# A change to a kernel

A Trainium2 kernel in raw Bass. Each change is traced through the code before it is run; then its result is given, and at the end why.

## The inputs

From the reference program:

~~~python
D_MODEL = 2048
BATCH = 1
SEQ = 256
DEPTH = 1
CHUNK = 64
D_MIX = D_MODEL
D_LRU = D_MIX // 2
D_POOL = D_MIX - D_LRU
LRU_HEADS = 16
LRU_HEAD_DIM = D_LRU // LRU_HEADS
CONV_WIDTH = 4
LRU_C = 8.0
POOL_WINDOWS = (2, 4, 8, 16)
POOL_GROUPS = len(POOL_WINDOWS)
POOL_GROUP_DIM = D_POOL // POOL_GROUPS
D_FF = ((8 * D_MODEL + 3 * 256 - 1) // (3 * 256)) * 256
N_MOD = 6
EPS = 1e-6
RET_HEADS = 4
RET_HEAD_DIM = 256
RET_WIDTH = RET_HEADS * RET_HEAD_DIM
RET_CHUNK = 128
RET_ROPE_THETA = 10000.0
MOBA_HEADS = 8
MOBA_HEAD_DIM = 128
MOBA_WIDTH = MOBA_HEADS * MOBA_HEAD_DIM
MOBA_BLOCK = 256
MOBA_TOPK = 3
MOBA_Q_CHUNK = 64
ROPE_THETA = 500000.0
ROT_DIM = MOBA_HEAD_DIM // 4
D_FF_2 = 5632
CONV_WIDTH_2 = 3
IN_SIZES = (RET_WIDTH, RET_WIDTH, RET_WIDTH, RET_WIDTH,
            MOBA_WIDTH, MOBA_WIDTH, MOBA_WIDTH,
            D_MODEL, D_MODEL)
IN_TOTAL = sum(IN_SIZES)
_drawn_inputs = setup_inputs
def setup_inputs(seed=0):
    out = dict(first_inputs(seed))
    for name, value in second_inputs(seed + 1).items():
        if name != "x":
            out[name + "_2"] = value
    return out
def setup_inputs(seed=0):
    import zlib
    import numpy as np
    out = dict(_drawn_inputs(seed))
    spreads = {}
    factors = {'g_norm_mix': 3.073,
     'b_conv': 3.804,
     'b_rg_a': 8.0,
     'b_rg_i': 8.0,
     'g_norm_ffn': 3.075,
     'ret_norm_w_2': 3.356,
     'conv_b_2': 8.0}
    for name, (base, spread) in spreads.items():
        noise = np.random.default_rng([zlib.crc32(name.encode()), seed]).standard_normal(out[name].shape)
        drawn = base * np.exp(spread * noise) if base else spread * noise
        out[name] = __import__('jax').numpy.asarray(drawn.astype(out[name].dtype))
    for name, factor in factors.items():
        out[name] = (out[name] * factor).astype(out[name].dtype)
    return out
~~~

## The kernel

This version passes the check below. Parts that the changes do not touch are left out, as marked.

~~~python
from contextlib import ExitStack
import concourse.bass as bass
import concourse.mybir as mybir
import numpy as np
F32 = mybir.dt.float32
F32R = mybir.dt.float32r
ACT = mybir.ActivationFunctionType
ALU = mybir.AluOpType
AX = mybir.AxisListType
P = 128
T = 256
D = 2048
DB = D // P
SLAB = 256
CHUNKS = 4
KT = DB // CHUNKS
RAW = 8
RING = 4
EPS = 1e-6
D_LRU = D // 2
LRU_HEAD = 64
LB = D_LRU // P
# ... lines 23 to 27 left out
N_MOD = 6
FFN_GROUPS = (8, 8, 6)
RET_HEADS, RET_DIM, RET_THETA = 4, 256, 10000.0
MOBA_HEADS, MOBA_DIM, MOBA_THETA = 8, 128, 500000.0
ROT = MOBA_DIM // 4
CONV_2 = 3
BIG = 3.0e38
IN_SLABS = (2 * D_LRU + D_LRU) // SLAB
OUT_SLABS = D // SLAB
IN2_SLABS = (4 * 1024 + 3 * 1024 + 2 * D) // SLAB
ADA_COLS = 1024
ADA_PARTS = N_MOD * D // ADA_COLS
ADA_FIRST = ADA_PARTS - 1
RIDE_PARTS = range(ADA_FIRST, ADA_PARTS)
ADA_ORDER = (2, 0, 3, 1, 4, 5, 8, 6, 9, 7, 10, 11)
# ... lines 43 to 67 stand in the diff
PARAMS = {}
# ... lines 69 to 80 left out
        self.base, self.done = 0, 0
# ... lines 82 to 84 left out
    def enter(self, i, per):
        self.outer, self.per = self.base + self.done, per
        self.base, self.done = self.outer + i * per, 0
    def leave(self, turns):
        assert self.done == self.per, (self.done, self.per)
        self.base, self.done = self.outer + turns * self.per, 0
def build(nc, dram, out):
    ctx = ExitStack()
    def at(name, shape, offset, dt=F32):
        return nc.alloc_sbuf_tensor_at(name, shape, dt, offset=offset)
# ... lines 95 to 101 left out
    H_AT = place(DB * 2 * T * 4)
    h_s = at("h_s", [P, DB, 2, T], H_AT, F32R)
    MID = place(DB * 2 * T * 4)
# ... lines 105 to 107 left out
    val = at("val", [P, 2, 2, T], val_at)
    val4 = at("val4", [P, 4, T], val_at)
    par = at("par", [P, N_PARAMS], place(N_PARAMS * 4))
    mod = at("mod", [P, N_MOD * DB], place(N_MOD * DB * 4))
    ident = at("ident", [P, P], place(P * 4))
    ones = at("ones", [P, P], place(P * 4))
    gain = at("gain", [P, DB], place(DB * 4))
# ... lines 115 to 132 left out
    F = place(0)
    mid_s = at("mid_s", [P, DB, 2, T], MID, F32R)
# ... lines 135 to 146 left out
    ride_2 = at("ride_2", [P, 2, 2, ADA_COLS], MID + 16384)
# ... lines 148 to 156 stand in the diff
    lru_t = at("lru_t", [P, LB, T], F + 28672)
    xc = at("xc", [P, LB, T], F + 36960)
# ... lines 159 to 180 left out
    def col(name, k=0, n=1):
        a = PARAMS[name][0] + k
        return par[:, a:a + n]
    ps = ctx.enter_context(nc.psum_tensor("ps", [P, 2, 2, 512], F32))
    pm = [ctx.enter_context(nc.psum_tensor(f"pm{k}", [P, 512], F32)) for k in range(4)]
# ... lines 186 to 193 left out
        slot, turn = LATE_SLOTS[(piece - first_late) % 4], (piece - first_late) // 4
# ... lines 195 to 197 left out
    def add_slot(j):
        if j < OUT_ADDS:
            slot = j % OUT_ADD_RING
            return add_out[:, slot, :], slot, j // OUT_ADD_RING + 1
# ... lines 202 to 210 stand in the diff
    hi_ready = sem("hi_ready")
    lo_ready = sem("lo_ready")
    chunk_used = sem("chunk_used")
    low_copied = sem("low_copied")
    evacuated = sem("evacuated")
# ... lines 216 to 225 left out
    ada_added = sem("ada_added")
# ... lines 227 to 231 left out
    ada_multiplied = sem("ada_multiplied")
    row_copied = sem("row_copied")
    ada_turned = sem("ada_turned")
    mod_ready = sem("mod_ready")
# ... lines 236 to 245 left out
    norm_t = sem("norm_t")
    norm_hi = sem("norm_hi")
    h_ready = sem("h_ready")
# ... lines 249 to 266 left out
    act_done = sem("act_done")
# ... lines 268 to 300 left out
    S_FFN = S_OUT + OUT_SLABS
    FFN_SPAN = sum(2 * n + OUT_SLABS for n in FFN_GROUPS)
    S_IN2 = S_FFN + FFN_SPAN
    S_MERGE = S_IN2 + IN2_SLABS
    S_OUT2 = S_MERGE + OUT_SLABS
    S_FFN2 = S_OUT2 + OUT_SLABS
    S_END = S_FFN2 + FFN_SPAN
    def groups(first):
        S, pairs = first, 0
# ... lines 310 to 314 left out
        for first in (S_FFN, S_FFN2):
# ... lines 316 to 319 left out
    block = ctx.enter_context(nc.Block())
    @block.sync
    def _(sp):
        sp.dma_start(par[:, :], dram["params"]).then_inc(params_loaded, 16)
        def load(pair, c, src, kt=KT):
            if not (isinstance(pair, int) and pair == 0):
                sp.wait_ge(lo_ready, 2 * CHUNKS * pair + c - RAW + 1)
            sp.dma_start(raw[:, c, 0:kt, :].rearrange("p k n -> p (k n)"), src).then_inc(raw_loaded[c], 16)
# ... lines 328 to 330 left out
        def load_ada(slot, n, i):
            part = ADA_ORDER[n]
            src = dram["w_ada"][2 * i * P:2 * i * P + 2 * P, part * ADA_COLS:(part + 1) * ADA_COLS]
            sp.dma_start(ada_slot(slot), src.rearrange("(k p) n -> p k n", p=P)).then_inc(ada_loaded[slot], 16)
        for piece in range(EARLY * PIECES):
            if piece >= EARLY_RING:
                sp.wait_ge(ada_multiplied, piece - EARLY_RING + 1)
# ... lines 338 to 345 stand in the diff
                    slot, _, free = ada_place(piece)
                    if free > 0:
                        sp.wait_ge(ada_multiplied, free)
                    else:
# ... lines 350 to 356 stand in the diff
                    where, slot, _ = add_slot(j)
# ... lines 358 to 369 stand in the diff
            if G < 2 * HALF_CHUNKS:
                slab, c = _early(G)
                load(G // (2 * CHUNKS), G % (2 * CHUNKS), dram["w_in"][slab, c])
                continue
            S, c = G // CHUNKS, G % CHUNKS
            if S < S_OUT:
# ... lines 376 to 398 stand in the diff
        with sp.Fori(0, OUT_SLABS // 2) as i:
            for c in range(2 * CHUNKS):
                w = (dram["w_ret_up_2"], dram["w_moba_up_2"])[c // 2 % 2]
                load(i + S_MERGE // 2, c, chunk(w, i * 2 + c // CHUNKS, c % 2))
# ... lines 403 to 409 stand in the diff
              .then_inc(stored, 16)
        sp.wait_ge(stored, 16 * len(OUT_BLOCKS))
    @block.gpsimd
    def _(pool):
        pool.memset(ones[:, :], 1.0).then_inc(constants, 1)
# ... lines 415 to 422 left out
        pool.wait_ge(chunk_used, 4)
        pool.dma_start(ident[:, :], dram["ident"]).then_inc(ident_loaded, 16)
        for w, sb in ((dram["w_rg_a"], rg_a), (dram["w_rg_i"], rg_i)):
            for k in range(2):
                pool.dma_start(sb[64 * k:64 * k + 64, :, 64 * k:64 * k + 64], w[k].rearrange("h i j -> i h j"))\
# ... lines 428 to 434 stand in the diff
        pool.dma_start(cmask[:, :], dram["cmask"]).then_inc(tables_loaded, 16)
        half = ROT // 2
        for j in range(8):
# ... lines 438 to 440 left out
            pair = qk_m[0:ROT, 2 * (j % 4):2 * (j % 4) + 2, j // 4, :]
# ... lines 442 to 444 left out
    def _(pe):
        def slab(S, s, acts, kt=KT, guard=None, tok=False, rides=False, after=None):
            if not (isinstance(S, int) and S < 2):
                pe.wait_ge(evacuated, evac_count_of(S) - 1)
            for c in range(CHUNKS):
                if guard is not None:
                    guard(c)
                multiply(CHUNKS * S + c, c, s, acts, c * kt, kt, c == 0, c == CHUNKS - 1, tok)
                if rides:
                    ride_along(CHUNKS * S + c)
                if after is not None:
                    after(c)
        def multiply(G, slot, s, acts, k0, kt, first, last, tok=False, ready=None):
# ... lines 458 to 477 left out
        offset = [HALF_SLABS]
        def evac_count_of(S):
            return S + offset[0]
        def multiply_ada(piece):
            n, i = piece // PIECES, piece % PIECES
            slot, times, _ = ada_place(piece)
            if i == 0 and n >= 2:
                pe.wait_ge(mod_ready, n - 1)
            pe.wait_ge(ada_loaded[slot], 16 * times)
            src = ada_slot(slot)
            for e in range(2):
                k = 2 * i + e
# ... lines 490 to 496 stand in the diff
            for j in range(4):
                mm = pe.matmul(pm[2 + n % 2][:, 2 * j:2 * j + 2], row[:, j * P:(j + 1) * P], sel[:, :],
# ... lines 499 to 511 stand in the diff
                if at == G:
                    multiply_ada(EARLY * PIECES + r)
            for n, at in LAST_RIDE.items():
                if at + (1 if n == 3 else 2) == G:
                    turn_ada(n)
            for n, at in LAST_ADD.items():
                if at + 2 == G:
                    turn_sums(n)
# ... lines 520 to 527 left out
        def closing(S, s, acts, kt, n, turn):
            pe.wait_ge(evacuated, evac_count_of(S) - 1)
            for c in range(CHUNKS):
                G = CHUNKS * S + c
# ... lines 532 to 562 left out
        def normed(k, n=None):
            def guard(c):
                if n is not None and c == 2:
                    sum_squares(n)
                pe.wait_ge(h_ready, DB * k + KT * (c + 1))
            return guard
# ... lines 569 to 571 left out
        for piece in range(EARLY * PIECES):
# ... lines 573 to 599 left out
        def half_slab(E, after=None):
# ... lines 601 to 607 left out
        for E in range(HALF_SLABS):
# ... lines 609 to 621 left out
            pe.wait_ge(pool_ready if c < 2 else y_ready, 2 * (c % 2 + 1))
# ... lines 623 to 651 stand in the diff
                with pe.Fori(1, OUT_SLABS // 2 - ends) as i:
# ... lines 653 to 729 left out
        pe.wait_ge(ret_ready, RET_HEADS)
# ... lines 731 to 740 stand in the diff
            slab(S_OUT2 + q, q, h_s, guard=merged if q == 0 else None)
# ... lines 742 to 744 left out
        ffn(S_FFN2, 3, 4, mid_s, h_s, n_in=3)
    @block.scalar
    def _(act):
        def convert(pair, s, c, kt=KT):
            G = 2 * CHUNKS * pair + CHUNKS * s + c
            act.wait_ge(raw_loaded[CHUNKS * s + c], 16 * (pair + 1))
            if not (isinstance(pair, int) and G < RING):
                act.wait_ge(chunk_used, G - RING + 1)
            act.activation(split[:, c, 0:kt, 0, :], raw[:, CHUNKS * s + c, 0:kt, :], ACT.Copy).then_inc(hi_ready, 1)
        def copy_low(E, s, used):
            act.wait_ge(chunk_used, used)
            if not (isinstance(E, int) and E < 2):
                act.wait_ge(evacuated, E - 1)
            act.activation(low[:, s, :, :], ps[:, s, :, T:2 * T], ACT.Copy).then_inc(low_copied, 1)
        offset = [HALF_SLABS]
        def turn(pair, s, mid=None, kt_next=KT, closes=False):
            for c in range(CHUNKS):
                if s == 0:
                    convert(pair, 1, c, kt_next)
                elif not (closes and c == CHUNKS - 1):
                    convert(pair + 1, 0, c, kt_next)
                if mid is not None:
                    mid(c)
            S = 2 * pair + s
# ... lines 769 to 775 stand in the diff
        def copy_rides(G):
# ... lines 777 to 803 left out
        def norm_block(k, shift, b):
# ... lines 805 to 813 stand in the diff
        for j in range(OUT_SLABS):
# ... lines 815 to 829 left out
        def half_turn(E, mid=None):
            for c in range(2):
                G = 2 * E + c
# ... lines 833 to 843 left out
        for E in range(HALF_SLABS):
# ... lines 845 to 904 left out
        for q in range(OUT_SLABS):
            def mid(c):
                if c == 0 and q >= 1:
                    square(1, q - 1)
                copy_rides(CHUNKS * (S_OUT + q) + c)
# ... lines 910 to 923 stand in the diff
                            act.activation(conv_o[:, 0, :, :], conv_o[:, 0, :, :], ACT.Silu).then_inc(act_done, 1)
                        if mid is not None:
                            mid(2 * i + 1, c)
                    turn(pair, 0, mid=mid and (lambda c: mid(2 * i, c)))
# ... lines 928 to 945 stand in the diff
                    hidden_pair(i)
# ... lines 947 to 956 left out
                        def mid(c):
                            if c == 0 and q >= 1:
                                square(n_sq, q - 1, pre)
# ... lines 960 to 1010 left out
        for q in range(IN2_SLABS):
            turn((S_IN2 + q) // 2, q % 2, mid=second_mid(q))
            if 24 <= q < 28:
                act.wait_ge(qkv_stored, q + 1)
                act.activation(g_r[:, 2 * (q - 24):2 * (q - 24) + 2, :], g_r[:, 2 * (q - 24):2 * (q - 24) + 2, :],
                               ACT.Silu).then_inc(act_done, 1)
# ... lines 1017 to 1023 stand in the diff
            for c in range(CHUNKS):
                if s == 0:
                    convert(pair, 1, c)
# ... lines 1027 to 1037 stand in the diff
        square(3, OUT_SLABS - 1, pre_2)
        ffn(S_FFN2, 4)
    @block.vector
    def _(dve):
        steps = Steps()
        def own(ins):
            ins.then_inc(dve_step, 1)
            dve.wait_ge(dve_step, steps.next())
        def convert(pair, s, c, kt=KT):
            G = 2 * CHUNKS * pair + CHUNKS * s + c
            dve.wait_ge(hi_ready, G + 1)
            dve.tensor_tensor(split[:, c, 0:kt, 1, :], raw[:, CHUNKS * s + c, 0:kt, :],
                              split[:, c, 0:kt, 0, :].bitcast(F32), ALU.subtract).then_inc(lo_ready, 1)
        unsplit = [0]
        def evacuate(E, s, dst, scale=None, plus=None):
# ... lines 1053 to 1059 left out
            else:
# ... lines 1061 to 1064 left out
                else:
                    ins = dve.tensor_tensor(dst, both, scale[:, :].unsqueeze(1).to_broadcast([P, 2, T]), ALU.mult)
# ... lines 1067 to 1073 stand in the diff
                else:
# ... lines 1075 to 1081 stand in the diff
            dve.tensor_tensor(mod[:, part * 8:part * 8 + 8].rearrange("p (h j) -> p h j", h=2),
                              pm[2 + n % 2][:, 0:8].rearrange("p (j h) -> p h j", h=2),
                              col("b_ada", part * 8, 8).rearrange("p (h j) -> p h j", h=2), ALU.add).then_inc(mod_ready, 1)
# ... lines 1085 to 1094 stand in the diff
                        dve.scalar_tensor_tensor(out=sums, in0=piece, scalar=c_act[:, k:k + 1], in1=sums,
                                                 op0=ALU.mult, op1=ALU.add).then_inc(ada_added, 1)
# ... lines 1097 to 1105 stand in the diff
                    finish_ada(n)
            add_rides(G)
# ... lines 1108 to 1132 left out
        def closing_rms(n, turn, between=lambda: None):
# ... lines 1134 to 1152 left out
        def inv_rms(n):
# ... lines 1154 to 1160 stand in the diff
        def norm_low(k, shift, b):
            dve.wait_ge(norm_hi, DB * k + b + 1)
            dve.scalar_tensor_tensor(out=h_s[:, b, 1, :], in0=scaled(k, b),
                                     scalar=mod[:, shift * DB + b:shift * DB + b + 1],
                                     in1=h_s[:, b, 0, :].bitcast(F32), op0=ALU.add, op1=ALU.subtract).then_inc(h_ready, 1)
        def norm(k, shift, blocks, after=lambda b: None):
            for b in blocks:
                norm_scaled(k, b).then_inc(norm_t, 1)
                if b > blocks[0]:
                    norm_low(k, shift, b - 1)
                    after(b - 1)
            norm_low(k, shift, blocks[-1])
            after(blocks[-1])
            dve.wait_ge(h_ready, DB * k + blocks[-1] + 1)
# ... lines 1175 to 1207 left out
        own(dve.scalar_tensor_tensor(out=lam_p[:, :], in0=lam_p[:, :], scalar=1.0, in1=lam_z[:, :],
                                     op0=ALU.add, op1=ALU.mult))
        own(dve.tensor_scalar(lam_e[:, :], lam, 0.0, None, ALU.min))
        own(dve.scalar_tensor_tensor(out=lam_z[:, :], in0=lam_p[:, :], scalar=-2.0, in1=lam_e[:, :],
                                     op0=ALU.mult, op1=ALU.add))
        own(dve.tensor_scalar(lam_8[:, :], lam_z[:, :], LRU_C, None, ALU.mult))
        dve.tensor_scalar(lam_n8[:, :], lam_z[:, :], -LRU_C, None, ALU.mult).then_inc(lam_ready, 1)
        def modulated_gain(scale, name, first, n):
            own(dve.scalar_tensor_tensor(out=gain[:, first:first + n], in0=mod[:, scale * DB + first:scale * DB + first + n],
                                         scalar=1.0, in1=col(name, first, n), op0=ALU.add, op1=ALU.mult))
# ... lines 1218 to 1238 left out
        for E in range(HALF_SLABS):
# ... lines 1240 to 1373 left out
        def residual_turn(S, k, gate, n_norm, pair, s, kt_next=KT, mid=None, last=False, pre=None):
# ... lines 1375 to 1410 left out
            def mid(c):
                if c == 0 and q == 0:
                    y_low(3)
                finish_rides(CHUNKS * (S_OUT + q) + c)
            return mid
        dve.wait_ge(mod_ready, 6)
        dve.wait_ge(x_loaded, 32)
# ... lines 1418 to 1427 stand in the diff
                tap = CONV_2 - 1 - j
                for b in range(2):
                    src = up_pad[:, s, b, tap:tap + T]
                    k = i * 2 + (base + b)
                    w = par[:, bass.ds(k + (PARAMS["conv_w_2"][0] + tap * 2 * FB), 1)]
                    dst = conv_o[:, s, b, :]
# ... lines 1434 to 1436 left out
                    else:
                        ins = dve.scalar_tensor_tensor(out=dst, in0=src, scalar=w, in1=dst, op0=ALU.mult, op1=ALU.add)
# ... lines 1439 to 1444 stand in the diff
                h0 = (first == S_FFN2) * (FB // 2) + pairs
                def hidden_pair(i, kt_next=KT, mid=None):
                    pair = i + gu // 2
# ... lines 1448 to 1457 left out
                def hidden(i, h):
                    if first == S_FFN:
                        a, b = val[:, 0, :, :], val[:, 1, :, :]
                    else:
                        a, b = conv_o[:, 0, :, :], conv_o[:, 1, :, :]
                    dve.wait_ge(act_done, h + 1 + act_before)
                    hid = (lambda part: mid_s[:, 2 * i:2 * i + 2, part, :]) if isinstance(i, int) else \
                        (lambda part: mid_s[:, bass.ds(i * 2, 2), part, :])
                    dve.tensor_tensor(hid(0), a, b, ALU.mult)
                    own(dve.tensor_tensor(b, a, b, ALU.mult))
                    dve.tensor_tensor(hid(1), b, hid(0).bitcast(F32), ALU.subtract).then_inc(mid_ready, 1)
# ... lines 1469 to 1486 stand in the diff
                        if c == 3:
                            inverse(3)
                    done = 1
                    hidden_pair(0, mid=mid)
                per = 1 if first == S_FFN else 2 * (CONV_2 - 1) + 4
                with dve.Fori(done, n - 1) as i:
                    steps.enter(i - done, per)
# ... lines 1494 to 1505 stand in the diff
                                if gate is None:
                                    dve.tensor_tensor(xs, xs, val[:, s, b, :], ALU.add)
                                else:
# ... lines 1509 to 1520 stand in the diff
                dve.scalar_tensor_tensor(out=x_t[:, b, :], in0=x_t[:, b, :], scalar=col("g_norm_final", b),
# ... lines 1522 to 1640 left out
        for m in range(OUT_SLABS):
            pair, s = (S_MERGE + m) // 2, m % 2
            for c in range(CHUNKS):
# ... lines 1644 to 1647 left out
                if c == 1:
                    if m == 0:
# ... lines 1650 to 1664 stand in the diff
            residual_turn(S_OUT2 + q, q, None, 3, (S_OUT2 + q) // 2, q % 2, pre=(3, mid_s, col("ffn_norm_w_2", 0, DB)))
        ffn(S_FFN2, 4, None, mid_s=h_s)
        closing_rms(4, 1, lambda: own(gained(OUT_SLABS - 1)))
        for at, n in OUT_BLOCKS:
# ... lines 1669 to 1671 left out
def chunked(w, kt=KT, order=None):
# ... lines 1673 to 1720 left out
        at = 0
# ... lines 1722 to 1730 left out
    dram = {k[3:]: nc.dram_tensor(k, v.shape, F32, kind="ExternalInput").ap() for k, v in arrays.items()}
# ... lines 1732 to 1735 left out
~~~

## The check

Each version is built for the chip and then run in the instruction-level simulator with its race detector on. The run must end, and the outputs must be finite and agree with the reference within bounds. A version can fail by a data race, a semaphore race, a deadlock, NaN or inf, wrong values, a read of memory that it has not written, or a refusal by the build. The simulator fills memory that was never written with NaN and refuses most reads of bytes that still belong to an earlier tile. The race detector takes semaphore waits and drains, with what follows from them, as order. Queue order serves between TensorE's matmuls and transposes, except in the row-tile case below; on another engine it does not order a compute instruction's write after an earlier compute instruction's read, whatever the distance. It also counts as data races, when nothing orders them, two engines on one PSUM bank and 32-partition quadrant, reads included; two matmuls from different row tiles of one tiling mode into one bank and quadrant; and two Pool instructions in which different Q7 cores both read or both write the same 16 partitions, the cores being counted from each operand's start partition. A wait on an engine's compute instruction covers its earlier compute instructions. Most reads of SBUF or PSUM bytes last written under another tensor's name are refused, padding included.

## Change 1, to the kernel above

~~~diff
--- before.py
+++ after.py
@@ -43,25 +43,33 @@
 PIECES = DB // 2
 EARLY = 2
 EARLY_RING = 4
-LATE_SLOTS = (4, 5, 0, 1)
+LATE_SLOTS = (0, 1, 4, 5)
 HALF_SLABS = 8
 HALF_CHUNKS = 2 * HALF_SLABS
-TENSOR_PARTS = 8
-OUT_ADDS = 2 * DB
+TENSOR_PARTS = 6
+TENSOR_LAST = 6
+TENSOR_PIECES = TENSOR_PARTS * PIECES + TENSOR_LAST
+SUMS = [(n, k) for n in range(TENSOR_PARTS, ADA_PARTS) for k in range(2 * TENSOR_LAST if n == TENSOR_PARTS else 0, DB)]
+OUT_ADDS = 28
 OUT_ADD_RING, FFN_ADD_RING = 6, 4
 def _early(G):
     half, r = divmod(G, HALF_CHUNKS)
     return r // 2, 2 * half + r % 2
 def _rides():
     at = [1, 1, 3, 3, 5, 5, 6, 6, 8, 8, 10, 10, 12, 12, 13, 13]
-    at += [HALF_CHUNKS + (r | 1) for r in range((TENSOR_PARTS - 4) * PIECES)]
+    at += [HALF_CHUNKS + 1 + 3 * (r // 2) for r in range(TENSOR_PIECES - 4 * PIECES)]
     return at
 RIDE_AT = _rides()
-X_AGAIN = RIDE_AT[-3] + RAW
-LAST_RIDE = {n: RIDE_AT[PIECES * (n - EARLY) + PIECES - 1] for n in range(EARLY, TENSOR_PARTS)}
-ADD_AT = [50 + 26 * j // 32 for j in range(OUT_ADDS)] + [CHUNKS * 22 + j for j in range(2 * DB)]
-LAST_ADD = {n: ADD_AT[DB * (n - TENSOR_PARTS) + DB - 1] for n in range(TENSOR_PARTS, ADA_PARTS)}
-RIDE_SLABS = (LAST_ADD[ADA_PARTS - 1] + 3) // CHUNKS + 1
+X_AGAIN = RIDE_AT[-1] + RAW + 1
+LAST_RIDE = {n: RIDE_AT[min(PIECES * (n - EARLY + 1), len(RIDE_AT)) - 1] for n in range(EARLY, TENSOR_PARTS + 1)}
+IN_SLABS_1, FFN_HALF = IN_SLABS + OUT_SLABS, 2 * FFN_GROUPS[0]
+PASS = CHUNKS * IN_SLABS_1
+PASS_CHUNKS = 2 * FFN_HALF
+DOWN_0 = PASS + 2 * PASS_CHUNKS
+ADD_AT = [50 + 27 * j // OUT_ADDS for j in range(OUT_ADDS)]
+ADD_AT += [PASS + 1 + j + j // 12 for j in range(24)]
+ADD_AT += [PASS + PASS_CHUNKS + 4 + 3 * j for j in range(9)] + [DOWN_0 + j for j in range(23)]
+LAST_ADD = {n: max(at for at, (m, _) in zip(ADD_AT, SUMS) if m == n) for n in range(TENSOR_PARTS, ADA_PARTS)}
 IN_ORDER = [*range(0, 4), *range(8, 12), *range(4, 8)]
 IN2_ORDER = [*range(16, 28), *range(0, 16), *range(28, 44)]
 V_SLABS = [*range(8, 12), *range(20, 24)]
@@ -148,9 +156,10 @@
     pool_x = at("pool_x", [P, 4, 2, WPAD + T], F + 16384)
     row = at("row", [P, 512], F + 25088)
     add_out = at("add_out", [P, OUT_ADD_RING, ADA_COLS], H_AT)
-    acc_out = at("acc_out", [P, 2, ADA_COLS], H_AT + 24576)
     add_ffn = at("add_ffn", [P, FFN_ADD_RING, ADA_COLS], F)
-    acc_ffn = at("acc_ffn", [P, 2, ADA_COLS], F + 16384)
+    acc_ada = at("acc_ada", [P, 2, ADA_COLS], F + 16384)
+    part_f = at("part_f", [P, FFN_GROUPS[0], 2, 2, T], MID)
+    down_0 = at("down_0", [P, DB, T], F + 24576)
     w_pool = at("w_pool_sb", [P, 4, 2, 256], MID + 8192)
     PAD = CONV - 1
     xr_pad = at("xr_pad", [P, LB, PAD + T], F + 28672)
@@ -202,9 +211,11 @@
         slot = (j - OUT_ADDS) % FFN_ADD_RING
         return add_ffn[:, slot, :], slot, len(range(slot, OUT_ADDS, OUT_ADD_RING)) + (j - OUT_ADDS) // FFN_ADD_RING + 1
     def ada_sums(n):
-        return (acc_out if n < 10 else acc_ffn)[:, n % 2, :]
+        return acc_ada[:, n % 2, :]
+    def sums_done(n):
+        return sum(m <= n for m, _ in SUMS)
     def scaled(k, b):
-        return xc[:, b % LB, :] if k == 0 else val4[:, b % 4, :]
+        return xc[:, b % LB, :] if k == 0 or b >= LB else val4[:, b % 4, :]
     def sem(name):
         return ctx.enter_context(nc.semaphore(name))
     raw_loaded = [sem(f"raw_loaded{k}") for k in range(RAW)]
@@ -338,8 +349,7 @@
             load_ada(piece % EARLY_RING, piece // PIECES, piece % PIECES)
             if piece in (10, 12):
                 load(0, piece // 2 - 5, dram["w_in"][0, piece // 2 - 5])
-        done_pairs = -(-(RIDE_SLABS * CHUNKS + RAW) // (2 * CHUNKS))
-        for G in range(2, done_pairs * 2 * CHUNKS):
+        for G in range(2, DOWN_0 + CHUNKS * OUT_SLABS):
             for r, at in enumerate(RIDE_AT):
                 if at + min(RAW, 3 + at // 2) == G:
                     piece = EARLY * PIECES + r
@@ -350,7 +360,7 @@
                         sp.wait_ge(norm_t, DB)
                     load_ada(slot, piece // PIECES, piece % PIECES)
             if G == X_AGAIN:
-                sp.wait_ge(ada_multiplied, TENSOR_PARTS * PIECES - 2)
+                sp.wait_ge(ada_multiplied, TENSOR_PIECES - 2)
                 sp.dma_start(x_t[:, :, :], dram["x_fm"].rearrange("(b p) t -> p b t", p=P)).then_inc(x_loaded, 16)
             for j, at in enumerate(ADD_AT):
                 if at == G - RAW:
@@ -358,12 +368,12 @@
                     if j == 0:
                         sp.wait_ge(chunk_used, CHUNKS * S_OUT)
                     elif j == OUT_ADDS:
-                        sp.wait_ge(ada_multiplied, TENSOR_PARTS * PIECES)
+                        sp.wait_ge(ada_multiplied, TENSOR_PIECES)
                     if OUT_ADD_RING <= j < OUT_ADDS:
                         sp.wait_ge(ada_added, j - OUT_ADD_RING + 1)
                     elif j >= OUT_ADDS + FFN_ADD_RING:
                         sp.wait_ge(ada_added, j - FFN_ADD_RING + 1)
-                    part, k = ADA_ORDER[TENSOR_PARTS + j // DB], j % DB
+                    part, k = ADA_ORDER[SUMS[j][0]], SUMS[j][1]
                     src = dram["w_ada"][k * P:(k + 1) * P, part * ADA_COLS:(part + 1) * ADA_COLS] if part < ADA_FIRST \
                         else dram["w_ada_late"][k * P:(k + 1) * P, part - ADA_FIRST]
                     sp.dma_start(where, src).then_inc(add_loaded[slot], 16)
@@ -376,23 +386,24 @@
                 src = dram["w_in"][S, c]
             elif S < S_FFN:
                 src = dram["w_out"][S - S_OUT, c]
+            elif G < DOWN_0:
+                half, r = divmod(G - PASS, PASS_CHUNKS)
+                e, c = divmod(r, 2) if half or r >= CHUNKS else (r % 2, r // 2)
+                src = (dram["w_ffn_gate"], dram["w_ffn_up"])[e % 2][e // 2, 2 * half + c]
             else:
-                s, i = S % 2, (S - S_FFN) // 2
-                if i == 0:
-                    s, c = G % 2, (G - CHUNKS * S_FFN) // 2
-                src = (dram["w_ffn_gate"], dram["w_ffn_up"])[s][i, c]
-                c = G % CHUNKS
-            load(S // 2, CHUNKS * (S % 2) + c, src)
-        def stream_ffn(wa, wb, wd, first, done):
+                src = dram["w_ffn_down0"][(G - DOWN_0) // CHUNKS, (G - DOWN_0) % CHUNKS]
+            load(G // (2 * CHUNKS), G % (2 * CHUNKS), src)
+        def stream_ffn(wa, wb, wd, first):
             for g, gu, n, down, kt, pairs in groups(first):
-                with sp.Fori(done if g == 0 else 0, n) as i:
+                if first == S_FFN and g == 0:
+                    continue
+                with sp.Fori(0, n) as i:
                     for c in range(2 * CHUNKS):
                         load(i + gu // 2, c, chunk((wa, wb)[c // CHUNKS], i + pairs, c % CHUNKS))
                 with sp.Fori(0, OUT_SLABS // 2) as i:
                     for c in range(2 * CHUNKS):
                         load(i + down // 2, c, chunk(wd[g], i * 2 + c // CHUNKS, c % CHUNKS), kt)
-        stream_ffn(dram["w_ffn_gate"], dram["w_ffn_up"], [dram[f"w_ffn_down{g}"] for g in range(3)], S_FFN,
-                   done_pairs - S_FFN // 2)
+        stream_ffn(dram["w_ffn_gate"], dram["w_ffn_up"], [dram[f"w_ffn_down{g}"] for g in range(3)], S_FFN)
         with sp.Fori(0, IN2_SLABS // 2) as i:
             for c in range(2 * CHUNKS):
                 load(i + S_IN2 // 2, c, chunk(dram["w_in_2"], i * 2 + c // CHUNKS, c % CHUNKS))
@@ -403,7 +414,7 @@
         with sp.Fori(0, OUT_SLABS // 2) as i:
             for c in range(2 * CHUNKS):
                 load(i + S_OUT2 // 2, c, chunk(dram["w_out_2"], i * 2 + c // CHUNKS, c % CHUNKS))
-        stream_ffn(dram["w_ffn_a_2"], dram["w_ffn_b_2"], [dram[f"w_ffn_down_2{g}"] for g in range(3)], S_FFN2, 0)
+        stream_ffn(dram["w_ffn_a_2"], dram["w_ffn_b_2"], [dram[f"w_ffn_down_2{g}"] for g in range(3)], S_FFN2)
         for j, (at, n) in enumerate(OUT_BLOCKS):
             sp.wait_ge(out_ready, j + 1)
             sp.dma_start(out.rearrange("(b p) t -> p b t", p=P)[:, at:at + n, :], out_t[:, at:at + n, :])\
@@ -428,7 +439,7 @@
                     .then_inc(side_loaded, 16)
         pool.wait_ge(chunk_used, HALF_CHUNKS)
         pool.dma_start(w_pool[:, :, :, :], dram["w_pool"].rearrange("g (k p) n -> p g k n", p=P)).then_inc(side_loaded, 16)
-        pool.wait_ge(chunk_used, CHUNKS * S_FFN)
+        pool.wait_ge(evacuated, S_FFN + 2 * (2 * FFN_GROUPS[0] + OUT_SLABS) + HALF_SLABS + FFN_HALF)
         pool.dma_start(rope_r[:, :, :], dram["rope_r"]).then_inc(tables_loaded, 16)
         pool.dma_start(rope_m[:, :, :], dram["rope_m"]).then_inc(tables_loaded, 16)
         pool.dma_start(decay[:, :, :], dram["decay"]).then_inc(tables_loaded, 16)
@@ -490,7 +501,7 @@
                 for h in range(2):
                     g = 32 * (2 * h + e)
                     mm = pe.matmul(pm[2 + n % 2][g:g + 1, :], c_act[:, k:k + 1], src[:, e, 512 * h:512 * h + 512],
-                                   start=(i == 0), stop=(i == PIECES - 1))
+                                   start=(i == 0), stop=(piece == TENSOR_PIECES - 1 or i == PIECES - 1))
             mm.then_inc(ada_multiplied, 1)
         def turn_ada(n):
             pe.wait_ge(row_copied, n + 1)
@@ -499,13 +510,13 @@
                                start=True, stop=True)
             mm.then_inc(ada_turned, 1)
         def turn_sums(n):
-            pe.wait_ge(ada_added, DB * (n - TENSOR_PARTS + 1))
-            pe.wait_ge(mod_ready, n - 1)
+            pe.wait_ge(ada_added, sums_done(n))
+            pe.wait_ge(mod_ready, n)
             sums = ada_sums(n)
             for j in range(8):
                 block = sums[:, j * P:(j + 1) * P] if ADA_ORDER[n] < ADA_FIRST else \
                     sums.rearrange("q (p j) -> q j p", j=8)[:, j, :]
-                mm = pe.matmul(pm[2 + n % 2][:, j:j + 1], block, ones[:, 0:1], start=True, stop=True)
+                mm = pe.matmul(pm[3 - n % 2][:, j:j + 1], block, ones[:, 0:1], start=True, stop=True)
             mm.then_inc(ada_turned, 1)
         def ride_along(G):
             for r, at in enumerate(RIDE_AT):
@@ -623,29 +634,43 @@
         for q in range(OUT_SLABS - 1):
             slab(S_OUT + q, q % 2, mid_s, guard=mixed if q == 0 else None, rides=True)
         closing(S_OUT + OUT_SLABS - 1, 1, mid_s, KT, 1, 0)
+        def half_pairs():
+            first_pair(S_FFN)
+            for e in range(2, 2 * FFN_HALF):
+                pe.wait_ge(evacuated, S_FFN + HALF_SLABS + e - 1)
+                for c in range(2):
+                    G, k0 = PASS + 2 * e + c, KT * (2 * (e // FFN_HALF) + c)
+                    multiply(G, G % RING, e % 2, h_s, k0, KT, c == 0, c == 1, ready=DB + k0 if e == FFN_HALF else None)
+                    ride_along(G)
         def first_pair(gu):
-            for i in range(2 * CHUNKS):
+            for i in range(CHUNKS):
                 G, s, c = CHUNKS * gu + i, i % 2, i // 2
                 if c == 0:
                     pe.wait_ge(evacuated, evac_count_of(gu + s) - 1)
-                multiply(G, G % RING, s, h_s, c * KT, KT, c == 0, c == CHUNKS - 1,
-                         ready=DB + c * KT if s == 0 else None)
+                multiply(G, G % RING, s, h_s, c * KT, KT, c == 0, c == 1, ready=DB + c * KT if s == 0 else None)
+                ride_along(G)
         def ffn(first, k_h, n_sq, h_s, mid_s, n_in=None):
             for g, gu, n, down, kt, pairs in groups(first):
                 done = 0
-                if g == 0:
-                    done = (RIDE_SLABS + 2 - S_FFN) // 2 if first == S_FFN else 1
-                    if first == S_FFN:
-                        first_pair(gu)
-                    for i in range(first == S_FFN, done):
-                        for s in range(2):
-                            slab(gu + 2 * i + s, s, h_s, guard=normed(k_h, n_in) if i + s == 0 else None,
-                                 rides=first == S_FFN)
-                with pe.Fori(done, n) as i:
-                    slab(i * 2 + gu, 0, h_s)
-                    slab(i * 2 + gu + 1, 1, h_s)
+                halves = first == S_FFN and g == 0
+                if halves:
+                    half_pairs()
+                    offset[0] = HALF_SLABS + FFN_HALF
+                    done = n
+                elif g == 0:
+                    done = 1
+                    for s in range(2):
+                        slab(gu + s, s, h_s, guard=normed(k_h, n_in) if s == 0 else None)
+                if not halves:
+                    with pe.Fori(done, n) as i:
+                        slab(i * 2 + gu, 0, h_s)
+                        slab(i * 2 + gu + 1, 1, h_s)
                 def hidden(c):
                     pe.wait_ge(mid_ready, (first == S_FFN2) * (FB // 2) + pairs + -(-kt * (c + 1) // 2))
+                if halves:
+                    for q in range(OUT_SLABS):
+                        slab(down + q, q % 2, mid_s, kt, guard=hidden if q == 0 else None, rides=True)
+                    continue
                 slab(down, 0, mid_s, kt, guard=hidden)
                 slab(down + 1, 1, mid_s, kt)
                 ends = first == S_FFN2 and g == len(FFN_GROUPS) - 1
@@ -731,10 +756,10 @@
         pe.wait_ge(moba_ready, MOBA_HEADS)
         with pe.Fori(0, OUT_SLABS) as m:
             for s, acts in ((0, o_r), (1, o_m)):
-                pe.wait_ge(evacuated, m * 2 + HALF_SLABS + S_MERGE + s - 1)
+                pe.wait_ge(evacuated, m * 2 + HALF_SLABS + FFN_HALF + S_MERGE + s - 1)
                 for c in range(2):
                     multiply(m * CHUNKS + CHUNKS * S_MERGE + 2 * s + c, 2 * s + c, s, acts, c * KT, KT, c == 0, c == 1)
-        offset[0] = HALF_SLABS + OUT_SLABS
+        offset[0] = HALF_SLABS + FFN_HALF + OUT_SLABS
         def merged(c):
             pe.wait_ge(merged_ready, 2 * (c + 1))
         for q in range(2):
@@ -769,7 +794,7 @@
             if not closes:
                 copy_low(S + offset[0], s, CHUNKS * S + CHUNKS)
         def copy_row(n):
-            act.wait_ge(ada_multiplied, PIECES * (n + 1))
+            act.wait_ge(ada_multiplied, min(PIECES * (n + 1), TENSOR_PIECES))
             if n >= 1:
                 act.wait_ge(ada_turned, n)
             act.activation(row[:, :], pm[2 + n % 2][:, :], ACT.Copy).then_inc(row_copied, 1)
@@ -805,9 +830,6 @@
             act.wait_ge(norm_t, DB * k + b + 1)
             act.activation(h_s[:, b, 0, :], scaled(k, b), ACT.Identity,
                            bias=mod[:, shift * DB + b:shift * DB + b + 1]).then_inc(norm_hi, 1)
-        def norm(k, shift):
-            for b in range(DB):
-                norm_block(k, shift, b)
         act.wait_ge(params_loaded, 16)
         act.activation(c_act[:, :], col("c", 0, DB), ACT.Silu).then_inc(c_ready, 1)
         act.wait_ge(x_loaded, 16)
@@ -910,14 +932,31 @@
             turn((S_OUT + q) // 2, q % 2, mid, closes=q == OUT_SLABS - 1)
         closing_squares(1, 1, 0)
         convert(S_FFN // 2, 0, CHUNKS - 1)
-        norm(1, 3)
+        for b in range(LB):
+            norm_block(1, 3, b)
+        def half_pairs():
+            for i in range(2 * PASS_CHUNKS):
+                G, e = PASS + i, i // 2
+                ahead = G + RING
+                convert(ahead // (2 * CHUNKS), ahead // CHUNKS % 2, ahead % CHUNKS)
+                if G == LAST_ADD[9] + 4:
+                    for b in range(LB, DB):
+                        norm_block(1, 3, b)
+                E = S_FFN + HALF_SLABS + e
+                if e >= FFN_HALF and e % 2 == 1 and i % 2 == 0:
+                    act.wait_ge(evacuated, E)
+                    act.activation(val[:, 0, :, :], val[:, 0, :, :], ACT.Silu).then_inc(act_done, 1)
+                if i in (2, 3):
+                    copy_low(S_FFN + HALF_SLABS + i - 2, i - 2, G + 1)
+                elif i >= CHUNKS and i % 2 == 1:
+                    copy_low(E, e % 2, G + 1)
         def ffn(first, n_sq, pre=None):
             for g, gu, n, down, kt, pairs in groups(first):
                 def hidden_pair(i, kt_next=KT, mid=None):
                     pair = i + gu // 2
                     def up_mid(c):
                         if c == 0 and first == S_FFN:
-                            act.wait_ge(evacuated, pair * 2 + (HALF_SLABS + 1))
+                            act.wait_ge(evacuated, pair * 2 + (offset[0] + 1))
                             act.activation(val[:, 0, :, :], val[:, 0, :, :], ACT.Silu).then_inc(act_done, 1)
                         elif c == 0:
                             act.wait_ge(val_ready, i + (pairs + 1))
@@ -928,18 +967,13 @@
                     turn(pair, 1, mid=up_mid, kt_next=kt_next)
                 done = 0
                 if first == S_FFN and g == 0:
-                    done = (RIDE_SLABS + 2 - S_FFN) // 2
-                    for i in range(2 * CHUNKS):
-                        ahead = CHUNKS * S_FFN + i + RING
-                        convert(ahead // (2 * CHUNKS), ahead // CHUNKS % 2, ahead % CHUNKS)
-                        if i == 2 * CHUNKS - 2:
-                            copy_low(gu + offset[0], 0, CHUNKS * gu + 2 * CHUNKS - 1)
-                    act.wait_ge(evacuated, gu + HALF_SLABS + 1)
-                    act.activation(val[:, 0, :, :], val[:, 0, :, :], ACT.Silu).then_inc(act_done, 1)
-                    copy_low(gu + 1 + offset[0], 1, CHUNKS * gu + 2 * CHUNKS)
-                    for i in range(1, done):
-                        hidden_pair(i)
-                elif g == 0:
+                    half_pairs()
+                    offset[0] = HALF_SLABS + FFN_HALF
+                    with act.Fori(0, OUT_SLABS // 2) as i:
+                        turn(i + down // 2, 0)
+                        turn(i + down // 2, 1)
+                    continue
+                if g == 0:
                     done = 1
                     hidden_pair(0, mid=lambda slab, c: root(3) if (slab, c) == (0, 2) else None)
                 with act.Fori(done, n - 1) as i:
@@ -1017,7 +1051,7 @@
             if q >= 28:
                 k = q - 28
                 sg, j = (sig_r, k) if k < 8 else (sig_m, k - 8)
-                act.wait_ge(evacuated, HALF_SLABS + S_IN2 + q + 1)
+                act.wait_ge(evacuated, HALF_SLABS + FFN_HALF + S_IN2 + q + 1)
                 act.activation(sg[:, 2 * j:2 * j + 2, :], val[:, q % 2, :, :], ACT.Sigmoid).then_inc(act_done, 1)
         for m in range(OUT_SLABS):
             pair, s = (S_MERGE + m) // 2, m % 2
@@ -1027,11 +1061,11 @@
                 else:
                     convert(pair + 1, 0, c)
                 if c == 1:
-                    copy_low(HALF_SLABS + S_MERGE + 2 * m, 0, CHUNKS * (S_MERGE + m) + 2)
-            copy_low(HALF_SLABS + S_MERGE + 2 * m + 1, 1, CHUNKS * (S_MERGE + m) + 4)
+                    copy_low(HALF_SLABS + FFN_HALF + S_MERGE + 2 * m, 0, CHUNKS * (S_MERGE + m) + 2)
+            copy_low(HALF_SLABS + FFN_HALF + S_MERGE + 2 * m + 1, 1, CHUNKS * (S_MERGE + m) + 4)
             act.wait_ge(merged_t, m + 1)
             act.activation(h_s[:, 2 * m:2 * m + 2, 0, :], val[:, 0, :, :], ACT.Copy).then_inc(merged_hi, 1)
-        offset[0] = HALF_SLABS + OUT_SLABS
+        offset[0] = HALF_SLABS + FFN_HALF + OUT_SLABS
         pre_2 = (3, mid_s, col("ffn_norm_w_2", 0, DB))
         for q in range(OUT_SLABS):
             turn((S_OUT2 + q) // 2, q % 2, lambda c: square(3, q - 1, pre_2) if c == 0 and q >= 1 else None)
@@ -1067,7 +1101,7 @@
             ins.then_inc(evacuated, 1)
             dve.wait_ge(evacuated, E + 1)
         offset = [HALF_SLABS]
-        def turn(pair, s, dst, mid=None, kt_next=KT, scale=None):
+        def turn(pair, s, dst, mid=None, kt_next=KT, scale=None, plus=None):
             for c in range(CHUNKS):
                 if s == 0:
                     convert(pair, 1, c, kt_next)
@@ -1075,7 +1109,7 @@
                     convert(pair + 1, 0, c, kt_next)
                 if mid is not None:
                     mid(c)
-            evacuate(2 * pair + s + offset[0], s, dst, scale)
+            evacuate(2 * pair + s + offset[0], s, dst, scale, plus)
         def finish_ada(n):
             part = ADA_ORDER[n]
             dve.wait_ge(ada_turned, n + 1)
@@ -1085,10 +1119,10 @@
         def add_rides(G):
             for j, at in enumerate(ADD_AT):
                 if at == G:
-                    k, sums = j % DB, ada_sums(TENSOR_PARTS + j // DB)
+                    (n, k), sums = SUMS[j], ada_sums(SUMS[j][0])
                     piece, slot, times = add_slot(j)
                     dve.wait_ge(add_loaded[slot], 16 * times)
-                    if k == 0:
+                    if j == 0 or SUMS[j - 1][0] < n:
                         dve.tensor_scalar(sums, piece, c_act[:, k:k + 1], None, ALU.mult).then_inc(ada_added, 1)
                     else:
                         dve.wait_ge(ada_added, j)
@@ -1097,9 +1131,12 @@
             for n, at in LAST_ADD.items():
                 if at + 3 == G:
                     part = ADA_ORDER[n]
-                    dve.wait_ge(ada_turned, n + 1)
-                    dve.tensor_tensor(mod[:, part * 8:part * 8 + 8], pm[2 + n % 2][:, 0:8], col("b_ada", part * 8, 8), ALU.add)\
-                       .then_inc(mod_ready, 1)
+                    dve.wait_ge(ada_turned, n + 2)
+                    here = mod[:, part * 8:part * 8 + 8]
+                    if n == TENSOR_PARTS:
+                        dve.wait_ge(mod_ready, n + 1)
+                    dve.tensor_tensor(here, pm[3 - n % 2][:, 0:8], here if n == TENSOR_PARTS else col("b_ada", part * 8, 8),
+                                      ALU.add).then_inc(mod_ready, 1)
         def finish_rides(G):
             for n, at in LAST_RIDE.items():
                 if at + 3 == G and n != 3:
@@ -1154,7 +1191,7 @@
             variance(n)
             inverse(n)
         def norm_scaled(k, b):
-            if b >= 4 and k > 0:
+            if 4 <= b < LB and k > 0:
                 dve.wait_ge(h_ready, DB * k + b - 3)
             return dve.scalar_tensor_tensor(out=scaled(k, b), in0=x_t[:, b, :], scalar=gain[:, b:b + 1],
                                             in1=rstd[:, :] if k == 0 else pm[1][:, T:2 * T], op0=ALU.mult, op1=ALU.mult)
@@ -1418,10 +1455,10 @@
         for q in range(OUT_SLABS):
             residual_turn(S_OUT + q, q, 2, 1, (S_OUT + q) // 2, q % 2, mid=out_mid(q))
         dve.wait_ge(ident_loaded, 16)
-        dve.wait_ge(mod_ready, 10)
-        modulated_gain(4, "g_norm_ffn", 0, DB)
+        dve.wait_ge(mod_ready, 9)
+        modulated_gain(4, "g_norm_ffn", 0, LB)
         closing_rms(1, 0, lambda: convert(S_FFN // 2, 0, CHUNKS - 1))
-        norm(1, 3, range(DB))
+        norm(1, 3, range(LB))
         def conv_2(s, i):
             base = s * FB
             for j in range(CONV_2):
@@ -1439,6 +1476,36 @@
                 if j < CONV_2 - 1:
                     own(ins)
             return ins
+        def half_pairs(hidden):
+            for i in range(2 * PASS_CHUNKS):
+                G, e = PASS + i, i // 2
+                ahead = G + RING
+                convert(ahead // (2 * CHUNKS), ahead // CHUNKS % 2, ahead % CHUNKS)
+                finish_rides(G)
+                late = G - LAST_ADD[8] - 4
+                if late == 0:
+                    dve.wait_ge(mod_ready, 10)
+                    modulated_gain(4, "g_norm_ffn", LB, LB)
+                if 0 <= late < 4:
+                    for b in range(LB + 2 * late, LB + 2 * late + 2):
+                        norm_scaled(1, b).then_inc(norm_t, 1)
+                if G == LAST_ADD[9] + 4:
+                    dve.wait_ge(mod_ready, 11)
+                    for b in range(LB, DB):
+                        norm_low(1, 3, b)
+                    dve.wait_ge(h_ready, 2 * DB)
+                    own(dve.tensor_tensor(gain[:, :], col("g_norm_final", 0, DB), col("attn_norm_w_2", 0, DB), ALU.mult))
+                E = S_FFN + HALF_SLABS + e
+                if i in (2, 3):
+                    evacuate(S_FFN + HALF_SLABS + i - 2, i - 2, part_f[:, 0, i - 2, :, :])
+                elif i >= CHUNKS and i % 2 == 1:
+                    pair, s = e % FFN_HALF // 2, e % 2
+                    if e < FFN_HALF:
+                        evacuate(E, s, part_f[:, pair, s, :, :])
+                    else:
+                        evacuate(E, s, val[:, s, :, :], plus=part_f[:, pair, s, :, :])
+                        if s == 1:
+                            hidden(pair, pair)
         def ffn(first, n_sq, gate, mid_s=mid_s, pre=None):
             scale = rstd if first == S_FFN2 else None
             for g, gu, n, down, kt, pairs in groups(first):
@@ -1469,18 +1536,13 @@
                 act_before = 0 if first == S_FFN else 4 + 16
                 done = 0
                 if first == S_FFN and g == 0:
-                    done = (RIDE_SLABS + 2 - S_FFN) // 2
-                    for i in range(2 * CHUNKS):
-                        ahead = CHUNKS * S_FFN + i + RING
-                        convert(ahead // (2 * CHUNKS), ahead // CHUNKS % 2, ahead % CHUNKS)
-                        if i >= 2 * CHUNKS - 2:
-                            evacuate(gu + i % 2 + offset[0], i % 2, val[:, i % 2, :, :])
-                    hidden(0, 0)
-                    for i in range(1, done):
-                        def mid(slab, c):
-                            finish_rides(CHUNKS * (S_FFN + slab) + c)
-                        hidden_pair(i, mid=mid)
-                elif g == 0:
+                    half_pairs(hidden)
+                    offset[0] = HALF_SLABS + FFN_HALF
+                    for q in range(OUT_SLABS):
+                        turn((down + q) // 2, q % 2, down_0[:, 2 * q:2 * q + 2, :],
+                             mid=lambda c: finish_rides(DOWN_0 + CHUNKS * q + c))
+                    continue
+                if g == 0:
                     def mid(c):
                         if c == 2:
                             variance(3)
@@ -1494,12 +1556,15 @@
                     hidden_pair(i)
                 steps.leave(n - 1 - done)
                 hidden_pair(n - 1, kt)
-                if g == 0 and gate is not None:
-                    dve.wait_ge(mod_ready, ADA_PARTS)
+                two = g == 1 and gate is not None
+                if two:
+                    dve.wait_ge(mod_ready, ADA_PARTS + 1)
                 if g < len(FFN_GROUPS) - 1:
                     with dve.Fori(0, OUT_SLABS // 2) as i:
+                        if two:
+                            steps.enter(i, 2)
                         for s in range(2):
-                            turn(i + down // 2, s, val[:, s, :, :])
+                            turn(i + down // 2, s, val[:, s, :, :], plus=down_0[:, bass.ds(i * 4 + 2 * s, 2), :] if two else None)
                             for b in range(2):
                                 k = i * 4 + (2 * s + b)
                                 xs = x_t[:, bass.ds(k, 1), :].rearrange("p b t -> p (b t)")
@@ -1509,12 +1574,13 @@
                                     dve.scalar_tensor_tensor(out=xs, in0=val[:, s, b, :],
                                                              scalar=mod[:, bass.ds(k + gate * DB, 1)],
                                                              in1=xs, op0=ALU.mult, op1=ALU.add)
+                    if two:
+                        steps.leave(OUT_SLABS // 2)
                 else:
                     for q in range(OUT_SLABS):
                         end = down + q + 1 == S_END
                         residual_turn(down + q, q, gate, n_sq, (down + q) // 2, q % 2,
                                       kt_next=kt if q < OUT_SLABS - 1 else KT, last=end, pre=pre)
-        own(dve.tensor_tensor(gain[:, :], col("g_norm_final", 0, DB), col("attn_norm_w_2", 0, DB), ALU.mult))
         ffn(S_FFN, 2, 5, pre=(2, h_s, gain))
         def final_x(k):
             for b in range(2 * k, 2 * k + 2):
@@ -1650,15 +1716,15 @@
                         dve.wait_ge(act_done, FB // 2 + 4 + 16)
                     if m >= 1:
                         dve.wait_ge(merged_ready, m)
-                    evacuate(HALF_SLABS + S_MERGE + 2 * m, 0, val[:, 0, :, :])
+                    evacuate(HALF_SLABS + FFN_HALF + S_MERGE + 2 * m, 0, val[:, 0, :, :])
                     own(dve.tensor_tensor(val[:, 0, :, :], val[:, 0, :, :], sig_r[:, 2 * m:2 * m + 2, :], ALU.mult))
-            evacuate(HALF_SLABS + S_MERGE + 2 * m + 1, 1, val[:, 1, :, :])
+            evacuate(HALF_SLABS + FFN_HALF + S_MERGE + 2 * m + 1, 1, val[:, 1, :, :])
             own(dve.tensor_tensor(val[:, 1, :, :], val[:, 1, :, :], sig_m[:, 2 * m:2 * m + 2, :], ALU.mult))
             dve.tensor_tensor(val[:, 0, :, :], val[:, 0, :, :], val[:, 1, :, :], ALU.add).then_inc(merged_t, 1)
             dve.wait_ge(merged_hi, m + 1)
             dve.tensor_tensor(h_s[:, 2 * m:2 * m + 2, 1, :], val[:, 0, :, :],
                               h_s[:, 2 * m:2 * m + 2, 0, :].bitcast(F32), ALU.subtract).then_inc(merged_ready, 1)
-        offset[0] = HALF_SLABS + OUT_SLABS
+        offset[0] = HALF_SLABS + FFN_HALF + OUT_SLABS
         dve.wait_ge(merged_ready, OUT_SLABS)
         own(dve.memset(up_pad[:, :, :, 0:PAD_2], 0.0))
         for q in range(OUT_SLABS):
~~~

### Trace

1. Hunks in order.
- Constants: LATE_SLOTS permuted; tensor ada pieces cut to 54; ADD_AT, LAST_ADD and X_AGAIN redefined; SUMS, PASS and DOWN_0 added.
- Buffers: `acc_ada` (F+16384), `part_f` (MID), `down_0` (F+24576); `scaled` uses xc for b >= LB.
- SP: chunk order for the half passes, adds through SUMS, `stream_ffn` skips group 0.
- Pool: the table loads wait on `evacuated`.
- PE: stop flag, `turn_sums` on pm[3 - n%2], `half_pairs`, offsets plus FFN_HALF.
- ACT: `copy_row` clamp, norm(1,3) split into blocks 0-7 and 8-15, `half_pairs`, offsets.
- DVE: `plus` in `turn`, sums finish, split norm, `half_pairs`, down_0 written and later added, `steps.enter(i, 2)`.

2. Constants. IN_SLABS=12, IN_SLABS_1=20, PASS=80, FFN_HALF=16, PASS_CHUNKS=32, DOWN_0=144=4*36. SUMS has 4+5*16=84 entries and ADD_AT has 28+24+9+23=84. By n: n=6 is j 0-3, n=7 j 4-19, n=8 j 20-35, n=9 j 36-51, n=10 j 52-67, n=11 j 68-83. LAST_ADD = {6:52, 7:68, 8:88, 9:105, 10:150, 11:166}. The last finish, G=169, lies inside the down slabs (144 to 175). The counts agree.

3. Rides. The new tail is 17,17,20,20,...,47, giving 16+22=38 rides, so pieces 16 to 53. LAST_RIDE is 6, 13, 26, 38, 47. Piece 53 (n=6, i=5) stops its group, and `copy_row(6)` waits for min(56,54)=54. k 0-11 come from TensorE and k 12-15 from SUMS. Whether the hidden half-slab code calls the ride helpers at G=28, 29, 40 and 41 is left out; `ada_place` is left out too. Before the change the x_t reload left out the last two pieces, 62 and 63, and now it leaves out 52 and 53. If first_late is a multiple of 4, both pairs sit in slots 0,1, so the permuted tuple matches.

4. Counts for `mod_ready` and `ada_turned`. Tensor parts 0-6 give 7, and sums n gives n+2. `turn_sums(n)` waits mod_ready n. Sums 6 on pm[3] needs finish_ada(5), count 6. Sums 7 on pm[2] needs finish_ada(6), count 7. Sums 8 on pm[3] needs sums 6, count 8. DVE waits `ada_turned` n+2, and for n=6 also mod_ready 7 before it reads `here`. The final 13 equals ADA_PARTS+1. This closes.

5. Does `acc_ada` clash with pool_x (F+16384) or row (F+25088)? It ends at F+24576, below row. pool_x's readers are left out. Each `evacuate` makes DVE wait on its own `evacuated`, and that covers earlier DVE reads up to slab 11. A read after that evacuation cannot be judged here.

6. `part_f` is 32768 bytes over mid_s. Its first write is the evacuation after G=82, and TensorE finished reading mid_s at chunk 79. For pair p, the evacuations read part_f[p], and then `hidden(p, p)` writes mid_s[2p:2p+2], the same 4096 bytes, after the `evacuated` wait. Names: mid_s is written before it is read. `down_0` spans F+24576 to F+40960 and covers part of xc (F+36960), but xc is last read before `dve.wait_ge(h_ready, 2 * DB)` and down_0 is first written in the down slabs. Pool's tables wait for 20+48+8+16=92 evacuations, which is the end of group 1's down pass. All three close.

7. Half passes on PSUM. For e=2 TensorE waits evacuated 29, so index 28 (e=0, the same slot) has gone. For e=16 it waits 43. For e=31 it waits 58, index 57 (e=29). ACT's `copy_low` follows chunk G and waits evacuated E-1. Silu for e=17 waits evacuated 45, the gate e=16 (index 44). SP's first four chunks interleave e=r%2, c=r//2, as `first_pair` does. These agree.

8. Steps. The `two` loop calls enter(i, 2) and leave(4), with four trips and two `turn`s each. That fits if `evacuate` with `plus` makes one `own` step; its body is left out.

9. First half of the split norm. DVE waits mod_ready 9, that is tensor 0-6, sums 6 and sums 7. ADA_ORDER[6]=8 and [7]=6, so gain blocks 0-7 and shift columns 48-55 are ready. ACT's `norm_block` waits `norm_t`, which DVE raises after that wait. Closed through norm_t.

10. Second half: who orders ACT's read of the shift? `norm_block(1, 3, b)` for b 8-15 uses `bias=mod[:, shift * DB + b:...]`, which is columns 56-63, part 7. ADA_ORDER[9]=7, so DVE writes these columns in `add_rides` at LAST_ADD[9]+3=108, where the tensor_tensor raises mod_ready to 11.
ACT runs the blocks at `G == LAST_ADD[9] + 4`=109. The only wait in the block is `act.wait_ge(norm_t, DB * k + b + 1)`, 25 to 32. DVE raises those counts at `late` 0 to 3, G=92 to 95, after `dve.wait_ge(mod_ready, 10)`. That is thirteen iterations before the part-7 write, so norm_t does not cover it. DVE's own `dve.wait_ge(mod_ready, 11)` at 109 does nothing for ACT.

11. Does any other ACT wait reach the write at 108? At i=29 ACT runs convert(113) first.
- `raw_loaded`: SP's load of 113 waits lo_ready 106, the convert DVE issued at G=101. The add for at=105, loaded just before, waits ada_added 48.
- `chunk_used` 110: TensorE chunk 109 needs lo_ready 110, DVE's convert at G=105, and evacuated 28+14-1=41, the evacuation of e=12 at G=105. TensorE's `turn_sums(9)` at 107 waits ada_added 52 and mod_ready 9, and it comes before DVE's write, which waits for its ada_turned.
- ACT's last `copy_low`, i=27, waited evacuated 40.
None of these follows DVE's iteration 108. The reverse direction gives nothing either: DVE's convert(112) waits hi_ready 113, which ACT raises at i=28, before its norm reads.

12. Could hidden lines close it? ACT's `convert`, `copy_low` and `half_pairs` are fully printed, and `copy_rides` is not called there. The body of `multiply` is left out, but its call at chunk 109 passes ready=None, and no printed TensorE path waits mod_ready 11. The Trainium skill says the engines run in parallel and meet only through semaphores, so DVE's write and ACT's bias read of mod[:, 56:64] are unordered.

13. Later places. DVE's `norm_low` for blocks 8-15 follows its own mod_ready 11 wait and the norm_hi wait. TensorE at e=16 takes ready = 24 and 28 for blocks 8-15. The gain rewrite follows h_ready 32. The gate reads follow mod_ready 13. None adds a fault.

14. Weighing. Slot, PSUM and count bookkeeping hold wherever lines are printed. The one failure found is ACT's bias read of mod part 7 at G=109, with no wait after the DVE write at G=108. The lack of an edge does not depend on the schedule, so the race detector should report it even where timing yields the right number. The unseen pool_x readers are a lesser risk of the same class. Forecast: a data race on mod.

Verdict before the run: it fails with a data race (chance of passing: 10 in 100).

### Result

The version failed with a data race.

~~~text
RaceCondition: Single-core race (core 0)
READ(mod_57) without proper synchronization with prior op WRITE(mod_57) which is DVE instruction #438, but this READ is only synchronized with DVE instructions through #433.
Prior Instruction I-15641 : DVE TensorTensor wait:S[ada_turned]>=11 out=[dt.float32@mod_57_set+56:[[96, 128], [1, 8]]] in=[dt.float32@pm2_set:[[512, 128], [1, 8]], dt.float32@par_56_set+72:[[640, 128], [1, 8]]] op=AluOpType.add  update:S[mod_ready]++1
Current Instruction I-12192 : ACT Activation wait:S[norm_t]>=25 out=[dt.float32r@h_s_51_set+4096:[[8192, 128], [1, 256]]] in=[dt.float32@xc_100_set:[[2048, 128], [1, 256]], dt.float32@mod_57_set+56:[[96, 128], [1, 1]], 1, 0] func=ActivationFunctionType.Identity  update:S[norm_hi]++1
~~~

## Trying a fix

Step 10 found this fault. The prior TensorTensor, with ada_turned>=11 and output offset 56, is the finish of sums 9; the current Activation, with norm_t>=25, is ACT's block 8 and reads mod column 56. ACT needs its own mod_ready 11 wait.

~~~diff
--- before.py
+++ after.py
@@ -941,4 +941,5 @@
                 convert(ahead // (2 * CHUNKS), ahead // CHUNKS % 2, ahead % CHUNKS)
                 if G == LAST_ADD[9] + 4:
+                    act.wait_ge(mod_ready, 11)
                     for b in range(LB, DB):
                         norm_block(1, 3, b)
~~~

The eleventh mod_ready increment is the part-7 write, so all eight bias reads follow it. DVE reaches that write at G=108 with hi_ready 113, which ACT raised before this wait, so no deadlock closes. Later increments come after DVE's own wait for 11, so the count is safe. The remaining risk is a second fault hidden behind this one, in pool_x, the left-out evacuate body or the step count of the down loop. Chance of passing: 82 in 100.

The patched version passed the check.

The run confirms that this missing order was the only fault the check reports; the patched version was not run on a chip. The patch cures it and keeps the split norm. An own wait is not the only cure, as the try has it: a count that DVE raised after its wait for `mod_ready` 11, and that ACT waited for, would carry the same order. It gives up only the freedom of ACT to start blocks 8 to 15, and what follows them in its queue, before the part-7 write. The same slip shows at no other printed place: blocks 0 to 7 follow DVE's wait for 9 through `norm_t`.

## Why change 1 failed

Engines run in parallel and meet only at semaphores, as the Trainium skill's architecture page has it, so a count orders only what its raiser did or waited for before. In the passing kernel DVE waited `mod_ready` 10, which there included n=9, before `norm(1, 3, range(DB))`, so `norm_t` carried the order. A chip could read a stale bias; not run.

The trace in hindsight. Step 10 decided it, and step 11's search of the other waits holds on recount. False in step 12: "no printed TensorE path waits mod_ready 11"; `turn_sums(11)` does, through `pe.wait_ge(mod_ready, n)`, but only at G=168, so the finding stands. False in step 3: "half-slab code" at G=40 and 41; SP's early order, `G < 2 * HALF_CHUNKS`, covers only the first 2*16=32 chunks. Steps 3, 5 and 8 left doubts on left-out lines (ride calls, pool_x readers, the body of `evacuate`); the patched version keeps all three parts, and its run shows no failure there in the simulator.

To carry over. When a norm is split so that its scale and shift become ready at different times, check that each engine's read of the shift is ordered after that shift's own write, for example by a wait on the count that the write raises or on a count raised after such a wait; a semaphore raised after the scale alone does not cover it.
